# A change to a kernel

A Trainium2 kernel in Tile. Each change is traced through the code before it is run; then its result is given, and at the end why.

## The inputs

From the reference program:

~~~python
D_MODEL = 1024
BATCH = 1
SEQ = 1024
DEPTH = 2
HEAD_DIM = 64
N_MIXERS = 2
A_Q_HEADS = 16
A_KV_HEADS = 4
A_HALF_WINDOW = 128
B_GROUPS = ((128, 1), (512, 4), (2048, 16))
B_Q_HEADS = 8
B_KV_HEADS = 2
D_FF = -(-8 * D_MODEL // (3 * 256)) * 256
A_QKV = (A_Q_HEADS + 2 * A_KV_HEADS) * HEAD_DIM
B_QKV = len(B_GROUPS) * (B_Q_HEADS + 2 * B_KV_HEADS) * HEAD_DIM
A_OUT = A_Q_HEADS * HEAD_DIM
B_OUT = B_Q_HEADS * HEAD_DIM
N_A_LAYERS = (DEPTH + 1) // 2
N_B_LAYERS = DEPTH // 2
RMS_EPS = 1e-6
NEG = -1e30
kernel_name = "hybrid_window_dilated_alibi_encoder"
_drawn_inputs = setup_inputs
def setup_inputs(seed: int = 0) -> dict:
    key = jax.random.key(seed)
    ks = jax.random.split(key, 16)
    D = D_MODEL
    nrm = lambda k, shape, scale: jax.random.normal(k, shape, jnp.float32) * scale
    return {
        "x": nrm(ks[0], (BATCH, SEQ, D), 1.0),
        "c": nrm(ks[1], (BATCH, D), 1.0),
        "ada_w": nrm(ks[2], (DEPTH, D, 6 * D), 0.5 * D ** -0.5),
        "ada_b": nrm(ks[3], (DEPTH, 6 * D), 0.1),
        "norm_mix": 1.0 + nrm(ks[4], (DEPTH, D), 0.05),
        "norm_ffn": 1.0 + nrm(ks[5], (DEPTH, D), 0.05),
        "ffn_w_in": nrm(ks[6], (DEPTH, D, 2 * D_FF), D ** -0.5),
        "ffn_w_out": nrm(ks[7], (DEPTH, D_FF, D), D_FF ** -0.5),
        "a_w_in": nrm(ks[8], (N_A_LAYERS, D, A_QKV), D ** -0.5),
        "a_w_out": nrm(ks[9], (N_A_LAYERS, A_OUT, D), A_OUT ** -0.5),
        "a_sink": nrm(ks[10], (N_A_LAYERS, A_Q_HEADS), 0.5),
        "b_w_in": nrm(ks[11], (N_B_LAYERS, D, B_QKV), D ** -0.5),
        "b_w_out": nrm(ks[12], (N_B_LAYERS, B_OUT, D), B_OUT ** -0.5),
        "final_norm": 1.0 + nrm(ks[13], (D,), 0.05),
    }
def setup_inputs(seed=0):
    import zlib
    import numpy as np
    out = dict(_drawn_inputs(seed))
    spreads = {}
    factors = {'norm_mix': 5.23, 'a_sink': 64.0}
    for name, (base, spread) in spreads.items():
        noise = np.random.default_rng([zlib.crc32(name.encode()), seed]).standard_normal(out[name].shape)
        drawn = base * np.exp(spread * noise) if base else spread * noise
        out[name] = jnp.asarray(drawn.astype(out[name].dtype))
    for name, factor in factors.items():
        out[name] = (out[name] * factor).astype(out[name].dtype)
    return out
~~~

## The kernel

This version passes the check below. Parts that the changes do not touch are left out, as marked.

~~~python
from collections import deque
from contextlib import ExitStack
import concourse.bass as bass
import concourse.tile as tile
from concourse import mybir
F = mybir.dt.float32
R = mybir.dt.float32r
I32 = mybir.dt.int32
AF = mybir.ActivationFunctionType
ALU = mybir.AluOpType
AX = mybir.AxisListType
P = 128
D = 1024
KT = D // P
T = 1024
HT = 512
NF = 22
# ... lines 18 to 25 left out
V_NM, V_NF, V_FN, V_C, V_AB = 0, 16, 32, 40, 48
V_W = 144
N_FIRST = 6
# ... lines 29 to 31 left out
PRE_BUFS = 4, 1
PRE = (2,) * 14
PRE_LAG = 4
N_DVE = 5
A_BUFS = 2
RAW1 = 3
FILL_A = ((0, 1), (2, 1), (3, 6), (4.5, 6), (19, 62), (31, 120), (31.5, 121), (32, 136))
FILL_B = ((0, 38), (4, 47), (8, 56), (17, 76), (19, 81), (20, 98), (20.5, 98), (22, 100), (33, 143), (38, 158), (41.5, 192), (60, 214))
# ... lines 40 to 49 stand in the diff
WAITS = (0, 2, 2, 1)
FIRST_D = tuple((d, 1) for d in range(8))
N_MAX = max(n for _, n in FIRST_D)
def f32(ap):
    return ap.bitcast(F)
def halves(t):
    return slice(t * HT, (t + 1) * HT)
def head_rows(par):
    return slice(64 * par, 64 * par + 64), slice(64 - 64 * par, 128 - 64 * par)
def run(steps):
    for _ in steps:
        pass
class Trunk:
# ... lines 63 to 69 stand in the diff
        return self.tc.tile_pool(name=name, bufs=1, reuse_waits="tile")
    def psum(self, name):
        return self.tc.tile_pool(name=name, bufs=1, space=bass.MemoryType.PSUM, reuse_waits="tile")
    def setup(self):
        nc, ctx, a = self.nc, self.ctx, self.a
        self.const = ctx.enter_context(self.sb("const"))
        self.main = ctx.enter_context(self.sb("main"))
        self.psn = ctx.enter_context(self.psum("psn"))
        self.banks = deque([(self.psn, "d", 2)])
        self.wslots = deque([(self.main, 2)])
        self.norm_bank = self.bank
# ... lines 81 to 83 left out
        self.vec = c.tile([P, V_W], F, name="vec")
        self.ones = c.tile([P, P], F, name="ones")
        self.cond = c.tile([P, KT], F, name="cond")
        self.mod = c.tile([P, 2, 48], F, name="mod")
# ... lines 88 to 90 left out
        nc.sync.dma_start(self.vec, a["vec"])
        nc.vector.memset(self.ones, 1.0)
        nc.scalar.activation(self.cond, self.vec[:, V_C:V_C + KT], AF.Silu)
    def setup_late(self):
# ... lines 95 to 97 left out
        nc.gpsimd.tensor_scalar(self.sink[:, 1], self.sink[:, 0], -1.0, None, op0=ALU.mult)
    def ada_columns(self, layer, acc, tr, pool, cols):
        nc = self.nc
        n = acc.shape[1] // P
        nc.vector.transpose(tr, acc)
        red = pool.tile([P, 4 * n], F, name="ada_r", tag="ada_r", bufs=2)
        nc.vector.tensor_reduce(red, tr.rearrange("p (b j) -> p b j", j=32), axis=AX.X, op=ALU.add)
        yield
        ps = self.norm_bank()
        rv = red.rearrange("p (j b) -> p b j", b=4)
        for b in range(4):
            nc.tensor.matmul(ps[32 * b:32 * b + 32, 0:n], lhsT=self.cst[:, C_SEL:C_SEL + 32], rhs=rv[:, b], start=True, stop=True)
        bias = self.vec[:, V_AB + 48 * layer:V_AB + 48 * layer + 48]
        nc.vector.tensor_tensor(self.mod[:, layer, cols], ps[:, 0:n], bias[:, cols], op=ALU.add)
    def ada_gain(self, layer, j, k0, k1):
# ... lines 113 to 126 stand in the diff
                else:
                    nc.vector.scalar_tensor_tensor(acc, w, s, acc, op0=ALU.mult, op1=ALU.add)
# ... lines 129 to 153 stand in the diff
    def load_w(self, src, w):
        pool, n = self.raw[0]
        self.raw.rotate(1)
        raw = pool.tile([P, D], F, name="raw", tag="raw", bufs=n)
        self.nc.sync.dma_start(raw, src)
        self.split_w(w, raw)
        return w
    def fetch(self):
        key = self.plan.popleft()
        src = self.a[key[0]][key[1:]]
        pool, n = self.wslots[0]
        self.wslots.rotate(-1)
        self.ready.append((key, self.load_w(src, pool.tile([P, 2, D], R, name="w", tag="w", bufs=n))))
    def weight(self, *key):
        while len(self.ready) < len(self.wslots) and self.plan:
            self.fetch()
        got, w = self.ready.popleft()
# ... lines 171 to 177 stand in the diff
            nc.scalar.activation(ssq, x, AF.Square)
        else:
            tag, n = self.sq
            sq = pool.tile([P, HT], F, name="sq", tag=tag, bufs=n)
            nc.scalar.activation(sq, x, AF.Square)
            self.summed = nc.vector.tensor_tensor(ssq, ssq, sq, op=ALU.add).ins
    def rms(self, ssq, eng=None):
        nc = self.nc
        ps = self.norm_bank()
        for j in range(4):
            mm = nc.tensor.matmul(ps[:, j:j + 1], lhsT=ssq[:, j * P:(j + 1) * P], rhs=self.ones[:, 0:1], start=True, stop=True)
        self.norm_mm = [mm.ins]
        st = self.main.tile([P, 3, 4], F, name="st", tag="nst", bufs=2)
        v, y, t = st[:, 0], st[:, 1], st[:, 2]
        nc.scalar.activation(v, ps[:, 0:4], AF.Copy, bias=EPS, scale=1.0 / D)
        e = eng or nc.gpsimd
        e.tensor_scalar(y.bitcast(I32), v.bitcast(I32), -0.5, float(0x5F3759DF), op0=ALU.mult, op1=ALU.add)
        for _ in range(3):
            e.tensor_tensor(t, y, y, op=ALU.mult)
            if eng is nc.vector:
                e.scalar_tensor_tensor(t, t, -0.5, v, op0=ALU.mult, op1=ALU.mult)
                self.newton = e.scalar_tensor_tensor(y, t, 1.5, y, op0=ALU.add, op1=ALU.mult).ins
            else:
                e.tensor_tensor(t, t, v, op=ALU.mult)
                e.tensor_scalar(t, t, -0.5, 1.5, op0=ALU.mult, op1=ALU.add)
                e.tensor_tensor(y, y, t, op=ALU.mult)
        rb = self.norm_bank()
# ... lines 205 to 208 left out
    def htile(self, shape, dtype=R):
        return self.main.tile([P] + shape, dtype, name="h", tag="h", bufs=8)
    def modulate(self, x, k, rb, layer, j, pool, h, low="v"):
# ... lines 212 to 223 left out
        for _ in range(KT // 2):
# ... lines 225 to 227 left out
    def norm_half(self, xs, ssq, layer, j, pool, eng=None, lows="v" * KT):
# ... lines 229 to 233 left out
    def acc3(self, ps, w, x, first, last):
        mm = self.nc.tensor.matmul
        mm(ps, lhsT=w[0], rhs=x[0], start=first, stop=False)
        mm(ps, lhsT=w[0], rhs=x[1], start=False, stop=False)
        mm(ps, lhsT=w[1], rhs=x[0], start=False, stop=last)
    def project_steps(self, ps, w, h, n=KT):
# ... lines 240 to 244 left out
    def project(self, ps, w, h):
        run(self.project_steps(ps, w, h))
# ... lines 247 to 252 left out
    def weave(self, unit, first, second):
        got = None
        gens = deque(g for g in (second, first) if g is not None)
        n = 0
        while gens:
# ... lines 258 to 261 left out
            except StopIteration as e:
                if g is first:
                    got = e.value
# ... lines 265 to 267 left out
        return got
# ... lines 269 to 277 left out
    def fill_step(self):
        self.made += 1
        with ExitStack() as es:
            if len(self.marks) > self.look:
                es.enter_context(self.tc.issue_after(self.marks[-1 - self.look]))
            try:
                next(self.fill[0])
            except StopIteration:
                self.fill.popleft()
    def project_rows(self, ps, w, h, c):
        ws = [(v[:, 0, k], v[:, 1, k]) for v in w for k in range(v.shape[2])]
        for k in range(KT):
# ... lines 290 to 312 stand in the diff
        return pool.tile([P, HT], F, name="ps_d", tag=tag, bufs=n)
# ... lines 314 to 333 stand in the diff
            pss[gu, t] = self.bank()
        pair = [self.project_steps(pss[gu, t], ws[gu], h) for gu in range(2)]
        for _ in range(KT):
            for p in pair:
                next(p, None)
            yield
# ... lines 340 to 397 stand in the diff
        tiles = [att.tile([P, per, width], F, name="p", tag="p", bufs=np) for _ in range(4 // per)]
        pt = [p[:, g] for p in tiles for g in range(per)]
        for p in tiles if zero else ():
            nc.gpsimd.memset(p[:, :, zero], 0.0)
        for g in range(4):
# ... lines 403 to 405 left out
            self.marks.append(mm.ins)
            nc.vector.tensor_tensor_reduce(pt[g][:, lo:hi], ps[:, lo:hi], bias[g][:, lo:hi], -1.0,
                                           -NEG if sink is None else sink[1][:, g:g + 1],
                                           op0=ALU.add, op1=ALU.min, accum_out=n[:, g:g + 1])
            yield
        if sink is not None:
            st = att.tile([P, 2, 4], F, name="st", tag="st", bufs=6)
            e, r = st[:, 0], st[:, 1]
            nc.vector.tensor_tensor(e, sink[0], n, op=ALU.add)
# ... lines 415 to 419 left out
        nc.vector.tensor_tensor(l, l, e, op=ALU.add)
        nc.vector.reciprocal(r, l)
        for g in range(4):
            if g < 3:
                nc.vector.tensor_scalar(pt[g][:, lo:hi], pt[g][:, lo:hi], r[:, g:g + 1], None, op0=ALU.mult)
# ... lines 425 to 427 left out
    def weigh(self, psp, att, pt, chunks, out, low, par):
# ... lines 429 to 431 left out
        todo = []
# ... lines 433 to 448 left out
        for _ in range(WAITS[len(chunks)]):
# ... lines 450 to 457 left out
    def stack_q(self, ps, par, out, view=lambda ap: ap):
# ... lines 459 to 462 left out
    def bias_tiles(self, pool, dist, slopes, bufs, eng=None):
        bs = []
        for s in slopes:
            b = pool.tile([P, 384], F, name="bias", tag="bias", bufs=bufs)
            (eng or self.nc.gpsimd).tensor_scalar(b[:, 0:dist.shape[1]], dist, -s, None, op0=ALU.mult)
            bs.append(b)
        return bs
    def out_spill(self, t, d, ps, layer, x_src, x_dst, ssq, pool):
        nc = self.nc
        x = pool.tile([P, HT], F, name="xst", tag="t2", bufs=self.t2)
        nc.sync.dma_start(x, x_src[d, :, halves(t)])
        self.residual(x, ps, layer, 2, d)
        nc.sync.dma_start(x_dst[d], x)
        self.square(x, d, ssq, pool)
        got = self.att.tile([P, HT], F, name="xm", tag="q", bufs=16)
        nc.sync.dma_start(got, x_dst[d])
        return got
    def start(self):
# ... lines 481 to 483 left out
        self.kh = [att.tile([P, T], R, name=f"kh{i}") for i in range(4)]
        self.kl = [att.tile([P, T], R, name=f"kl{i}") for i in range(4)]
        self.vt = att.tile([P, 8, 4, P], R, name="vt")
        self.q = {}
        self.plan.extend(("a_w_q", 1, g) for g in range(4) if 6 + g >= N_FIRST)
        self.plan.extend(("a_w_k", j) for j in range(2))
        self.plan.extend(("a_w_q", p, g) for p in range(2) for g in range(4))
# ... lines 491 to 498 stand in the diff
        self.raw2 = self.raw2_es.enter_context(self.sb("raw2"))
        with self.sb("start") as st, self.sb("first") as sf, self.psum("ps_start") as psp:
            xs = [[], []]
            ssq1 = st.tile([P, HT], F, name="ssq1")
            def load_x(t, i):
                xs[t].append(self.htile([4, HT], F) if (t, i) == (1, 0) else st.tile([P, 4, HT], F, name="xs", tag="xs", bufs=2))
                for k in range(0, 4, 2):
                    nc.sync.dma_start(xs[t][i][:, k:k + 2], a["x"][4 * i + k:4 * i + k + 2, :, halves(t)].rearrange("k p q -> p k q"))
            def tiles(t):
                return [xs[t][k // 4][:, k % 4] for k in range(KT)]
            self.norm_bank = lambda: psp.tile([P, HT], F, name="ps_n", tag="n")
# ... lines 510 to 512 left out
            ssq = self.new_ssq(sf)
            for k in range(KT):
                self.square(tiles(0)[k], k, ssq, st)
            rb = self.rms(ssq, nc.vector)
            pss = [self.bank() for _ in range(2)] + [psp.tile([P, HT], F, name=f"ps{i}") for i in range(N_FIRST - 2)]
            h = [self.new_h()]
            wss, raws = [], []
            def load_ada(d0, n):
                ws = []
                for i in range(n):
                    w = self.htile([2 * D], F)
                    nc.sync.dma_start(w, a[f"ada_w0_{d0}"][:, 2 * i * D:2 * (i + 1) * D])
                    ws += [w[:, c:c + 2 * P * n] for c in range(0, 2 * D, 2 * P * n)]
                wss.append(ws)
                for d in range(d0, d0 + n):
                    raw = sf.tile([P, N_FIRST * P], F, name="raw1", tag="raw1", bufs=RAW1)
# ... lines 529 to 532 left out
            for ci, (d0, n) in enumerate(FIRST_D):
# ... lines 534 to 538 left out
                acc, acc2, pr = (sf.tile([P, 2 * P * N_MAX], F, name="acc0", tag=tag, bufs=A_BUFS)[:, 0:2 * P * n] for tag in ("acc0", "acc1", "acc2"))
# ... lines 540 to 567 left out
            for j in range(2):
                self.k_out_a(j, 0, pss[2 + j])
            for i in range(4, N_FIRST):
                self.q_out_a((i - 2) // 4, (i - 2) % 4, 0, pss[i])
            self.raw = deque([(self.main, 1), (self.raw2, 1)])
            with self.tc.issue_after(self.loaded):
                for _ in range(2):
                    self.fetch()
                load_x(1, 1)
            for k in range(KT):
                self.square(tiles(1)[k], k, ssq1, st)
            h.append(self.norm_half(tiles(1), ssq1, 0, 0, st, lows=LOWS["start"]))
        return h
    def k_out_a(self, j, t, ps):
        nc = self.nc
        for par in range(2):
            own, other = head_rows(par)
            hd = self.kh[2 * j + par]
            nc.scalar.activation(hd[own, halves(t)], ps[own], AF.Copy)
            nc.scalar.activation(hd[other, halves(t)], ps[own], AF.Copy)
            low = self.kl[2 * j + par]
            self.evac = nc.vector.tensor_tensor(low[own, halves(t)], ps[own], f32(hd[own, halves(t)]), op=ALU.subtract).ins
            nc.gpsimd.tensor_copy(low[other, halves(t)], f32(low[own, halves(t)]))
    def q_out_a(self, p, g, t, ps):
        for par in range(2):
            o = self.att.tile([P, HT], R, name="q", tag="q", bufs=16)
            self.stack_q(ps, par, o)
# ... lines 595 to 601 stand in the diff
        self.banks = deque([(self.psn, "d", 2)])
        self.wslots = deque([(self.main, 2)])
        self.norm_bank = self.bank
        kh, kl, vt, q = self.kh, self.kl, self.vt, self.q
        x_mid = self.dram.tile([KT, P, HT], F, name="x_mid_a")
        def k_tile(j, t):
            ps = self.bank()
            self.project(ps, self.weight("a_w_k", j), h[t])
            self.k_out_a(j, t, ps)
        def v_tile(w, tb):
            ps = self.bank()[:, 0:256]
            self.project_rows(ps, w, h[tb // 4], slice((tb % 4) * P, (tb % 4) * P + P))
            pv = ps.rearrange("p (h d) -> p h d", d=64)
            nc.scalar.activation(vt[:, tb, :, 0:64], pv, AF.Copy)
            self.evac = nc.vector.tensor_tensor(vt[:, tb, :, 64:128], pv, f32(vt[:, tb, :, 0:64]), op=ALU.subtract).ins
        def q_tile(p, g, t):
            ps = self.bank()
            yield from self.project_steps(ps, self.weight("a_w_q", p, g), h[t])
            self.q_out_a(p, g, t, ps)
        with self.raw2_es, sb("pre_w") as prew, sb("pre") as pre:
            self.norm_bank = lambda: psp.tile([P, HT], F, name="ps_n", tag="o", bufs=2)
            self.banks += [(psp, tag, 2) for tag in BANKS_A]
            bg = self.ada_steps(0, (2, 3, 4), pre, *PRE_BUFS)
            self.ada_pe = PRE_PE
            w = prew.tile([P, 3, KT, 256], R, name="wv")[:, 0:2]
            todo = deque(PRE)
            done = []
            def step():
                done.append(self.evac)
                with ExitStack() as s:
                    if len(done) > PRE_LAG:
                        s.enter_context(self.tc.issue_after(done[-1 - PRE_LAG]))
                    for _ in range(todo.popleft()):
                        next(bg, None)
# ... lines 636 to 652 left out
        self.banks = deque([(self.psn, "d", 2)])
        self.norm_bank = self.bank
        wp, wk = (es.enter_context(sb(n)) for n in ("probs_a", "work_a"))
        self.raw = deque([(self.main, 1)])
        dist = wp.tile([P, 384], F, name="dist")
        nc.sync.dma_start(dist, a["dist"][:, 0:384])
        def first(hd, b, bias):
# ... lines 660 to 680 left out
        def out_0(d):
            ps = self.bank()
            yield from out_proj(ps, d, oTs[0])
            if d == 0:
                spill["ssq"] = self.new_ssq(wk)
                spill["x"] = []
            spill["x"].append(self.out_spill(0, d, ps, layer, x_src, x_mid, spill["ssq"], wk))
            if d == KT - 1:
                spill["h"] = self.norm_half(spill["x"], spill["ssq"], layer, 1, wk)
# ... lines 690 to 692 left out
        pend = deque()
        for i, (t, hd, b) in enumerate(units):
            if i % 16 == 0:
                oTs.append([[self.htile([4, HT]) for _ in range(2)] for _ in range(2)])
# ... lines 697 to 702 left out
            pt = self.weave(i, first(hd, b, bias), second(*pend.popleft()) if len(pend) > 1 else None)
            pend.append((hd, b, pt, oTs[t]))
        while self.fill:
            self.fill_step()
        while pend:
# ... lines 708 to 714 stand in the diff
            nc.sync.dma_start(self.xs[0][k], x_mid[k])
        self.ffn_more()
        ssq = self.new_ssq(self.pool)
        for d in range(KT):
            ps = self.bank()
            run(out_proj(ps, d, oTs[1]))
            x = self.xs[1][d]
            nc.sync.dma_start(x, x_src[d, :, halves(1)])
# ... lines 723 to 732 stand in the diff
            self.plan.extend(("b_w_q", 2, g) for g in range(4))
        self.plan.extend([("b_w_k", 1)] * 2 + [("b_w_q", 1, g) for g in range(4)])
# ... lines 735 to 743 stand in the diff
        dram = self.dram
        vd = dram.tile([T, 3, 2, P], F, name="vd")
        qd = dram.tile([3, 4, 2, P, T], F, name="qd")
        od = [None, dram.tile([P, 4, T], F, name="od1"), dram.tile([P, 4, 2, HT], F, name="od2")]
        sd = [[dram.tile([2, 64, 64], F, name=f"sd{t}_{i}") for i in range(3)] for t in range(2)]
        ad = [[dram.tile([8, HT], F, name=f"ad{t}_{i}") for i in range(3)] for t in range(2)]
        es = ExitStack()
        psp = es.enter_context(self.psum("psb"))
        self.banks = deque([(self.psn, "d", 2)])
        self.wslots = deque([(self.main, 2)])
        self.norm_bank = self.bank
        kp = es.enter_context(sb("att_b"))
        self.raw = deque([(self.main, 1), (kp, 1)])
# ... lines 757 to 767 left out
        def part(gi, t, ap):
            if gi == 0:
                return ap[:, halves(t)]
# ... lines 771 to 786 left out
        def v_tile(w, tb, pool):
# ... lines 788 to 792 left out
            nc.vector.tensor_tensor(vs[:, :, 64:128], pv, f32(vs[:, :, 0:64]), op=ALU.subtract)
            nc.sync.dma_start(vd[tb * P:(tb + 1) * P].rearrange("p g h d -> p (g h) d"), f32(vs))
        def q_tile(gi, g, t):
            ps = self.bank()
            yield from self.project_steps(ps, self.weight("b_w_q", gi, g), h[t])
            for par in range(2):
                o = kp.tile([P, HT], R, name="qo", tag="qo", bufs=3)
                n = (1, 4, 16)[gi]
                self.stack_q(ps, par, o if gi == 0 else o.rearrange("p (r i) -> p r i", r=n), view(gi))
                nc.sync.dma_start(qd[gi, g, par, :, halves(t)], f32(o))
        self.banks += [(psp, tag, 2) for tag in BANKS_B]
        with sb("pre_b") as pre:
            raws = [pre.tile([P, 768], F, name="rawv", tag="rawv", bufs=4) for _ in range(4)]
            w = []
            for t in range(2):
                run(k_tile(2, t))
# ... lines 809 to 811 left out
                for g in range(4):
                    run(q_tile(2, g, t))
                    if t == 0:
                        w.append(pre.tile([P, 2, 768], R, name=f"wv{g}"))
                        self.split_w(w[g], raws[g])
                if t == 0:
                    w = [x.rearrange("p s (k f) -> p s k f", f=384) for x in w]
# ... lines 819 to 825 stand in the diff
            src = vd[:, gi, kv]
            if gi == 0:
                nc.sync.dma_start(f32(v[:, 1:8]), src[64:T - 64].rearrange("(c p) d -> p c d", p=P))
                nc.sync.dma_start(f32(v[0:64, 0]), src[T - 64:T] if t else src[0:64])
                nc.gpsimd.memset(f32(v[64:128, 0]), 0.0)
# ... lines 831 to 838 left out
        def first(gi, kv, u, q2, bias, v):
            kh, kl = ks[gi]
            lo, hi, k0, bo, zero = 0, 256, 0, 0, None
            if gi == 0:
                lo, hi = (64 if u == 0 else 0), (192 if u == 7 else 256)
                k0 = u * P - 64
                chunks = [(lo, v[:, u], P), (P, v[:, (u + 1) % 8], P)]
                zero = slice(192, 256) if u == 7 else None
            elif gi == 1:
# ... lines 848 to 850 left out
                chunks = [(j * P, v[:, u // 2 * 2 + j], P) for j in range(2)]
                zero = slice(0, 64) if u % 2 else slice(192, 256)
            else:
                hi, k0 = P, u * P
                chunks = [(0, v[:, u], P)]
# ... lines 856 to 896 left out
        def alphas(t):
# ... lines 898 to 900 left out
            wt = wk.tile([64, 3, 64], F, name="wt", tag="wt", bufs=1)
# ... lines 902 to 921 left out
        def out_load(t, i):
            if t == 0:
                x = self.htile([2, 2, HT], F)
                got = [x[:, 0], x[:, 1]]
            else:
                got = [tile2(wk, *c) for c in (("q2", 2), ("pp", 3))[i:i + 1] * 2]
# ... lines 928 to 934 left out
        def combine_load(t, i):
            got = out_load(t, i)
            rest = (("p", 3),) * 3 if t == 1 and i == 0 else (("pp", 3), ("v", 2), ("v", 2))
# ... lines 938 to 942 left out
        def combine(t, i, got):
# ... lines 944 to 946 left out
            for j in range(2):
                g = 2 * i + j
                o2, o3, *al = (x[:, j] for x in got)
                s, w2, w3 = (wk.tile([P, HT], F, name=n, tag="t2", bufs=self.t2) for n in ("s", "w2", "w3"))
# ... lines 951 to 991 left out
        got = {}
        for i, (gi, kv, u) in enumerate(units):
# ... lines 994 to 1008 left out
            pend.append((gi, kv, u) + self.weave(i, first(gi, kv, u, q2, bias, v), second(*pend.popleft()) if len(pend) > 1 else None))
# ... lines 1010 to 1014 left out
            elif i == 33:
                stat_out(0, 0)
                alphas(0)
                got[0] = combine_load(0, 0)
            elif i in (35, 37):
                combine(0, (i - 35) // 2, got[0])
                if i == 35:
                    got[0] = combine_load(0, 1)
# ... lines 1023 to 1026 left out
        stat_out(0, 1)
        alphas(1)
        got = [combine_load(1, 0)]
        while pend:
            run(second(*pend.popleft()))
        got.append(combine_load(1, 1))
# ... lines 1033 to 1045 stand in the diff
            ps = self.bank()
            run(out_proj(ps, d, oTs[1]))
            x = self.xs[1][d]
            nc.sync.dma_start(x, x_src[d, :, halves(1)])
# ... lines 1050 to 1057 stand in the diff
        if self.layers[0] == 0:
            h = self.start()
        else:
            h = self.start_plain()
        x_src = a["x"]
        for n, layer in enumerate(self.layers):
            early = (self.layer_a if layer == 0 else self.layer_b)(h, x_src)
            last = n == len(self.layers) - 1
            h, self.ys = [], []
            x_src = None if last else self.dram.tile([KT, P, T], F, name="xd")
            def finish(t, ssq):
                if last:
                    rb = self.rms(ssq, nc.vector if t else None)
                    self.ys += [lambda k=k, rb=rb: final(t, k, rb) for k in range(KT)]
                    if t == 1:
                        with self.tc.issue_after(self.newton):
                            for y in self.ys:
                                y()
                else:
                    h.append(self.norm_half(self.xs[t], ssq, self.layers[n + 1], 0, self.pool, nc.vector, "v" * KT if t else LOWS["b_start"]))
                    for k in range(KT):
                        nc.sync.dma_start(x_src[k, :, halves(t)], self.xs[t][k])
            def final(t, k, rb):
# ... lines 1081 to 1087 stand in the diff
        nc, a = self.nc, self.a
        self.plan_b()
        self.setup_late()
        h = []
        with self.sb("startp") as st:
            run(self.ada_steps(1, range(6), st))
            for t in range(2):
                ssq = self.new_ssq(st)
                xs = [st.tile([P, HT], F, name=f"xs{t}_{k}") for k in range(KT)]
                for k in range(KT):
                    nc.sync.dma_start(xs[k], a["x"][k, :, halves(t)])
                    self.square(xs[k], k, ssq, st)
                h.append(self.norm_half(xs, ssq, 1, 0, st))
# ... lines 1101 to 1114 left out
def _arrays(np, i):
    c = np.ascontiguousarray
    def cols(w, idx):
# ... lines 1118 to 1165 left out
~~~

## The check

Each version is built for the chip and then run in the instruction-level simulator with its race detector on. The run must end, and the outputs must be finite and agree with the reference within bounds. A version can fail by a data race, a semaphore race, a deadlock, NaN or inf, wrong values, a read of memory that it has not written, or a refusal by the build. The simulator fills memory that was never written with NaN and refuses most reads of bytes that still belong to an earlier tile. Tile gives a tile its slot at its first write; tiles of one tag take their slots in the order in which the code first writes them, while other ready work may be reordered; a deadlock over slots is found when the kernel is built.

## Change 1, to the kernel above

~~~diff
--- before.py
+++ after.py
@@ -40,10 +40,13 @@
 BANKS_A, BANKS_B = "", "to"
 COMB = "vvvpvp", "vvpvvv"
 LOOK_A, LOOK_B = 3, 4
-EARLY_A = 3
-ORDER_A = "x0 raw act act2 wo aux t2 x1"
-ORDER_B = "t2 raw act act2 aux x0 wo x1"
-FFN_T2, FFN_SQ = 3, 2
+EARLY = 2
+ORDER_A = "x0 raw act wo aux t2 x1 w4 hx"
+ORDER_B = "t2 raw act aux x0 wo x1 w4 hx"
+FFN_T2 = 4
+SUMS = 2
+ACTS = 4
+BG_STEPS = 12
 LAST_N = 0, 0, 0, 0, 1, 1, 1, 2
 SUMS_AT = 2, 5
 LOWS = dict(start="pppvpppv", a_half1="vpvvpvvp", b_start="ppppvvvv", b_half0="vvvvpppp", b_half1="vvvpvvvp")
@@ -63,7 +66,7 @@
     def __init__(self, ctx, tc, a, out, layers=(0, 1)):
         self.tc, self.nc, self.a, self.out, self.layers = tc, tc.nc, a, out, layers
         self.ctx = ctx
-        self.t2, self.sq = 3, ("t2", 3)
+        self.t2, self.sq, self.ssq = 3, ("t2", 3), ("ssq", 1)
         self.plan, self.ready = deque(), deque()
         self.ada_pe = False
     def sb(self, name):
@@ -113,14 +116,14 @@
         off = (V_NF if j else V_NM) + 8 * layer
         self.nc.vector.scalar_tensor_tensor(self.gain[:, layer, j, k0:k1], self.mod[:, layer, 24 * j + 8 + k0:24 * j + 8 + k1], 1.0,
                                             self.vec[:, off + k0:off + k1], op0=ALU.add, op1=ALU.mult)
-    def ada_steps(self, layer, chunks, pool, bufs=2, abufs=1):
+    def ada_steps(self, layer, chunks, pool, bufs=2, abufs=1, width=D):
         nc = self.nc
         rest = iter(())
-        for c in chunks:
-            acc = pool.tile([P, D], F, name="ada_acc", tag="ada_acc", bufs=abufs)
+        for c0 in [c * D + e for c in chunks for e in range(0, D, width)]:
+            acc = pool.tile([P, width], F, name="ada_acc", tag="ada_acc", bufs=abufs)
             for k in range(KT):
-                w = pool.tile([P, D], F, name="ada_w", tag="ada_w", bufs=bufs)
-                nc.sync.dma_start(w, self.a["ada_w"][layer, k * P:(k + 1) * P, c * D:(c + 1) * D])
+                w = pool.tile([P, width], F, name="ada_w", tag="ada_w", bufs=bufs)
+                nc.sync.dma_start(w, self.a["ada_w"][layer, k * P:(k + 1) * P, c0:c0 + width])
                 s = self.cond[:, k:k + 1]
                 if k == 0:
                     nc.vector.tensor_scalar(acc, w, s, None, op0=ALU.mult)
@@ -129,25 +132,25 @@
                 if k == ADA_LATE:
                     run(rest)
                 yield
-            rest = self.ada_end(layer, c, acc, pool, bufs)
+            rest = self.ada_end(layer, c0 // P, acc, pool, bufs)
             next(rest)
             yield
         run(rest)
-    def ada_end(self, layer, c, acc, pool, bufs):
+    def ada_end(self, layer, j0, acc, pool, bufs):
+        n = acc.shape[1] // P
+        cols = slice(j0, j0 + n)
         if self.ada_pe:
             yield
             ps = self.norm_bank()
-            for j in range(KT):
+            for j in range(n):
                 self.nc.tensor.matmul(ps[:, j:j + 1], lhsT=acc[:, j * P:(j + 1) * P], rhs=self.ones[:, 0:1], start=True, stop=True)
-            cols = slice(8 * c, 8 * c + 8)
-            self.nc.vector.tensor_tensor(self.mod[:, layer, cols], ps[:, 0:KT], self.vec[:, V_AB + 48 * layer:V_AB + 48 * layer + 48][:, cols], op=ALU.add)
-            if c in (1, 4):
-                self.ada_gain(layer, c // 3, 0, KT)
-            return
-        tr = pool.tile([P, D], F, name="ada_t", tag="ada_w", bufs=bufs)
-        yield from self.ada_columns(layer, acc, tr, pool, slice(8 * c, 8 * c + 8))
+            self.nc.vector.tensor_tensor(self.mod[:, layer, cols], ps[:, 0:n], self.vec[:, V_AB + 48 * layer:V_AB + 48 * layer + 48][:, cols], op=ALU.add)
+        else:
+            tr = pool.tile([P, n * P], F, name="ada_t", tag="ada_w", bufs=bufs)
+            yield from self.ada_columns(layer, acc, tr, pool, cols)
+        c = j0 // 8
         if c in (1, 4):
-            self.ada_gain(layer, c // 3, 0, KT)
+            self.ada_gain(layer, c // 3, j0 % 8, j0 % 8 + n)
     def split_w(self, w, raw):
         self.nc.scalar.activation(w[:, 0], raw, AF.Copy)
         self.nc.gpsimd.tensor_tensor(w[:, 1], raw, f32(w[:, 0]), op=ALU.subtract)
@@ -171,7 +174,8 @@
         assert got == key, (got, key)
         return w
     def new_ssq(self, pool):
-        return pool.tile([P, HT], F, name="ssq", tag="ssq", bufs=1)
+        tag, n = self.ssq
+        return pool.tile([P, HT], F, name="ssq", tag=tag, bufs=n)
     def square(self, x, k, ssq, pool):
         nc = self.nc
         if k == 0:
@@ -290,23 +294,23 @@
             self.acc3(ps, (h[k][0][:, c], h[k][1][:, c]), ws[k], k == 0, k == KT - 1)
     def residual(self, x, ps, layer, c, d):
         self.nc.vector.scalar_tensor_tensor(x, ps, self.mod[:, layer, c * 8 + d:c * 8 + d + 1], x, op0=ALU.mult, op1=ALU.add)
-    def ffn_begin(self, layer, name, n_act, order):
-        self.layer, self.n_act = layer, n_act
+    def ffn_begin(self, layer, name, order):
+        self.layer = layer
         self.fes = ExitStack()
         pools = {n: self.fes.enter_context(self.sb(n + "_" + name)) for n in order.split()}
-        self.pool, praw, self.pact, self.pact2, self.paux, px0, self.pwo, px1 = (pools[n] for n in ("t2", "raw", "act", "act2", "aux", "x0", "wo", "x1"))
+        self.pool, praw, self.pact, self.paux, px0, self.pwo, px1, self.pw4, self.phx = (pools[n] for n in ("t2", "raw", "act", "aux", "x0", "wo", "x1", "w4", "hx"))
         self.psf = self.fes.enter_context(self.psum("psf_" + name))
-        self.t2, self.sq = FFN_T2, ("sq", FFN_SQ)
-        self.raw = deque([(self.main, 1), (praw, 1)])
+        self.t2, self.sq, self.ssq = FFN_T2, ("t2", FFN_T2), ("sum", SUMS)
+        self.raw = deque([(self.main, 1), (praw, 2), (praw, 2)])
         self.wslots = deque([(self.main, 2)])
-        self.banks = deque([(self.psf, "d", 6)])
+        self.banks = deque([(self.psf, "b", 6), (self.psf, "b", 6), (self.psf, "b", 6), (self.psn, "d", 2)])
         self.norm_bank = lambda: self.psn.tile([P, HT], F, name="ps_d", tag="d", bufs=2)
         self.xs = [[pool.tile([P, HT], F, name=f"x{t}_{k}") for k in range(KT)] for t, pool in enumerate((px0, px1))]
         self.hf = [None, None]
-        self.acts, self.wos = {}, {}
+        self.acts = {}
         self.bg = None
     def ffn_more(self):
-        self.wslots = deque([(self.main, 2)] * 2 + [(self.paux, 1)])
+        self.wslots = deque([(self.main, 2)] * 2)
     def bank(self):
         pool, tag, n = self.banks[0]
         self.banks.rotate(-1)
@@ -314,20 +318,20 @@
     def step(self):
         if self.bg is not None:
             next(self.bg, None)
-    def act_tile(self, f):
-        if f not in self.acts:
-            pool, n = (self.pact2, 1) if f % self.n_act == 3 else (self.pact, 3)
-            self.acts[f] = pool.tile([P, 2, T], R, name="act", tag="act", bufs=n)
-        return self.acts[f]
+    def act_tile(self, f, t):
+        if (f, t) not in self.acts:
+            self.acts[f, t] = self.pact.tile([P, 2, HT], R, name="act", tag="act", bufs=ACTS)
+        return self.acts[f, t]
+    def split_act(self, f, t, u):
+        act = self.act_tile(f, t)
+        self.nc.scalar.activation(act[:, 0], u, AF.Copy)
+        self.nc.vector.tensor_tensor(act[:, 1], u, f32(act[:, 0]), op=ALU.subtract)
     def swiglu(self, f, t, gate, up):
         nc = self.nc
-        act = self.act_tile(f)
         s = self.pool.tile([P, HT], F, name="silu", tag="t2", bufs=self.t2)
         nc.scalar.activation(s, gate, AF.Silu)
-        u = self.pool.tile([P, HT], F, name="u", tag="t2", bufs=self.t2)
-        nc.vector.tensor_tensor(u, s, up, op=ALU.mult)
-        nc.scalar.activation(act[:, 0, halves(t)], u, AF.Copy)
-        nc.vector.tensor_tensor(act[:, 1, halves(t)], u, f32(act[:, 0, halves(t)]), op=ALU.subtract)
+        nc.vector.tensor_tensor(up, s, up, op=ALU.mult)
+        self.split_act(f, t, up)
     def up_steps(self, layer, f, h, pss, t):
         ws = [self.weight("ffn_w_in", layer, f, gu) for gu in range(2)]
         for gu in range(2):
@@ -340,58 +344,167 @@
     def up_early(self, layer, spill):
         spill["up"] = {}
         yield from self.up_steps(layer, 0, spill["h"], spill["up"], 0)
-    def up(self, f, ts=(0, 1)):
+    def up(self, f, t):
         pss = {}
-        if len(ts) == 1:
-            run(self.up_steps(self.layer, f, self.hf[ts[0]], pss, ts[0]))
-        else:
-            for gu in range(2):
-                w = self.weight("ffn_w_in", self.layer, f, gu)
-                for t in ts:
-                    pss[gu, t] = ps = self.bank()
-                    self.project(ps, w, self.hf[t])
-                    self.step()
-        for t in ts:
-            self.swiglu(f, t, pss[0, t], pss[1, t])
-        if 1 in ts:
-            self.wos[f] = self.pwo.tile([P, 2, D], R, name="wo", tag="wo", bufs=3)
-            self.load_w(self.a["ffn_w_out"][self.layer, f * P:(f + 1) * P, :], self.wos[f])
-    def down(self, fs, finish=None):
+        run(self.up_steps(self.layer, f, self.hf[t], pss, t))
+        self.swiglu(f, t, pss[0, t], pss[1, t])
+    def joined(self, h):
+        x = self.pool.tile([P, HT], F, name="hj", tag="t2", bufs=self.t2)
+        self.nc.vector.tensor_tensor(x, f32(h[0]), f32(h[1]), op=ALU.add)
+        return x
+    def split_h(self, h, x):
+        self.nc.scalar.activation(h[0], x, AF.Copy)
+        self.nc.vector.tensor_tensor(h[1], x, f32(h[0]), op=ALU.subtract)
+    def h_sums(self):
+        nc = self.nc
+        h0, h1 = self.hf
+        n = KT // 2
+        v = nc.vector.tensor_tensor
+        ts = {}
+        for i in (1, 2, 4):
+            tiles = [self.phx.tile([P, 2, 2, HT], R, name="hx", tag="hx", bufs=6) for _ in range(2)]
+            ts[i] = [(x[:, j, 0], x[:, j, 1]) for x in tiles for j in range(2)]
+        for k in range(n):
+            x, y = self.joined(h0[k]), self.joined(h1[k])
+            v(y, y, x, op=ALU.subtract)
+            self.split_h(ts[1][k], y)
+            x = self.joined(h1[k + n])
+            v(x, x, y, op=ALU.subtract)
+            self.split_h(ts[2][k], x)
+            y = self.joined(h0[k + n])
+            v(y, y, x, op=ALU.subtract)
+            self.split_h(ts[4][k], y)
+        self.hb = {"11": h0[:n], "21": h0[n:], "22": h1[n:], 1: ts[1], 2: ts[2], 4: ts[4]}
+    def h_last(self):
+        nc = self.nc
+        v = nc.vector.tensor_tensor
+        n = KT // 2
+        h1 = self.hf[1]
+        for k in range(n):
+            x, y = self.joined(h1[k + n]), self.joined(h1[k])
+            v(x, x, y, op=ALU.subtract)
+            self.split_h(h1[k], x)
+        self.hb[3] = h1[:n]
+    def seven(self, f, gu, use):
+        nc = self.nc
+        v = nc.vector.tensor_tensor
+        r = []
+        for i in range(2):
+            pool, n = self.raw[0]
+            self.raw.rotate(1)
+            r.append(pool.tile([P, D], F, name="raw", tag="raw", bufs=n))
+            nc.sync.dma_start(r[i], self.a["ffn_w_in"][self.layer, f + i, gu])
+        (a11, a12), (a21, a22) = ((x[:, 0:HT], x[:, HT:D]) for x in r)
+        def wt():
+            return self.main.tile([P, 2, D], R, name="w", tag="w", bufs=2)
+        w1 = wt()
+        self.split_w(w1, r[0])
+        w4 = self.pw4.tile([P, 2, HT], R, name="w4", tag="w4", bufs=2)
+        self.split_w(w4, a22)
+        v(a11, a11, a21, op=ALU.subtract)
+        v(a21, a21, a22, op=ALU.add)
+        v(a22, a22, a11, op=ALU.subtract)
+        v(a12, a12, a22, op=ALU.subtract)
+        w2 = wt()
+        self.split_w(w2, r[1])
+        w3 = wt()
+        self.split_w(w3, r[0])
+        def product(w, c, b):
+            ps = self.psf.tile([P, HT], F, name="ps_b", tag="b", bufs=6)
+            for k in range(KT // 2):
+                cc = slice(c * HT + k * P, c * HT + k * P + P)
+                self.acc3(ps, (w[:, 0, cc], w[:, 1, cc]), self.hb[b][k], k == 0, k == KT // 2 - 1)
+            return ps
+        def room():
+            return self.pool.tile([P, HT], F, name="sum", tag="sum", bufs=SUMS)
+        u = room()
+        nc.scalar.activation(u, product(w1, 0, "11"), AF.Copy)
+        c11 = product(w1, 1, "21")
+        v(c11, c11, u, op=ALU.add)
+        use(0, 0, c11)
+        v(u, product(w2, 1, 2), u, op=ALU.add)
+        p5 = product(w2, 0, 1)
+        u4 = room()
+        v(u4, p5, u, op=ALU.add)
+        c12 = product(w3, 1, "22")
+        v(c12, c12, u4, op=ALU.add)
+        use(0, 1, c12)
+        v(u, product(w3, 0, 3), u, op=ALU.add)
+        v(p5, p5, u, op=ALU.add)
+        use(1, 1, p5)
+        c21 = product(w4, 0, 4)
+        v(c21, c21, u, op=ALU.add)
+        use(1, 0, c21)
+    def gates(self, f):
+        got = {}
+        def use(i, t, ps):
+            got[i, t] = s = self.pool.tile([P, HT], F, name="silu", tag="t2", bufs=self.t2)
+            self.nc.scalar.activation(s, ps, AF.Silu)
+        self.seven(f, 0, use)
+        return got
+    def ups(self, f, got):
+        def use(i, t, ps):
+            self.nc.vector.tensor_tensor(ps, ps, got[i, t], op=ALU.mult)
+            self.split_act(f + i, t, ps)
+        self.seven(f, 1, use)
+    def load_wo(self, f, e, pool, tag, bufs):
+        pr, n = self.raw[0]
+        self.raw.rotate(1)
+        raw = pr.tile([P, D], F, name="raw", tag="raw", bufs=n)
+        self.nc.sync.dma_start(raw.rearrange("p (i d) -> p i d", i=2),
+                               self.a["ffn_w_out"][self.layer, f * P:(f + 2) * P, e * HT:(e + 1) * HT].rearrange("(i p) d -> p i d", p=P))
+        w = pool.tile([P, 2, D], R, name="w" if tag == "w" else "wo", tag=tag, bufs=bufs)
+        self.split_w(w, raw)
+        return w
+    def down_tile(self, f, wo, t, d):
+        ps = self.bank()
+        for i in range(2):
+            c = slice(i * HT + d % 4 * P, i * HT + d % 4 * P + P)
+            act = self.acts[f + i, t]
+            self.acc3(ps, (wo[:, 0, c], wo[:, 1, c]), (act[:, 0], act[:, 1]), i == 0, i == 1)
+        self.residual(self.xs[t][d], ps, self.layer, 5, d)
+    def down(self, f):
+        for e in range(2):
+            wo = self.load_wo(f, e, self.pwo, "wo", 1)
+            for t in range(2):
+                for d in range(4 * e, 4 * e + 4):
+                    self.down_tile(f, wo, t, d)
+    def down_last(self, f, finish):
+        wos = [self.load_wo(f, 0, self.pwo, "wo", 1), self.load_wo(f, 1, self.main, "w", 2)]
         for t in range(2):
-            ssq = self.new_ssq(self.pool) if finish else None
+            ssq = self.new_ssq(self.pool)
             for d in range(KT):
-                dd = slice(d * P, (d + 1) * P)
-                ps = self.bank()
                 with ExitStack() as es:
-                    if finish and t == 1 and d in SUMS_AT:
+                    if t == 1 and d in SUMS_AT:
                         es.enter_context(self.tc.issue_after(self.norm_mm[SUMS_AT.index(d)]))
-                    for f in fs:
-                        act, wo = self.acts[f], self.wos[f]
-                        self.acc3(ps, (wo[:, 0, dd], wo[:, 1, dd]), (act[:, 0, halves(t)], act[:, 1, halves(t)]), f == fs[0], f == fs[-1])
-                self.residual(self.xs[t][d], ps, self.layer, 5, d)
-                if finish:
-                    self.square(self.xs[t][d], d, ssq, self.pool)
-                    with self.tc.issue_after(self.summed):
-                        for y in self.ys[:LAST_N[d]]:
-                            y()
-                    del self.ys[:LAST_N[d]]
-            if finish:
-                if t == 1:
-                    self.norm_bank = self.bank
-                finish(t, ssq)
+                    self.down_tile(f, wos[d // 4], t, d)
+                self.square(self.xs[t][d], d, ssq, self.pool)
+                with self.tc.issue_after(self.summed):
+                    for y in self.ys[:LAST_N[d]]:
+                        y()
+                del self.ys[:LAST_N[d]]
+            if t == 1:
+                self.norm_bank = self.bank
+            finish(t, ssq)
     def plan_up(self, layer, *fs):
         self.plan.extend(("ffn_w_in", layer, f, gu) for f in fs for gu in range(2))
     def ffn(self, early, finish):
-        todo = []
-        blocks = [[0]] + [[f, f + 1] for f in range(1, NF - 3, 2)] + [[NF - 3, NF - 2, NF - 1]]
-        prev = None
-        for blk in blocks:
-            for i, f in enumerate(blk):
-                self.up(f, (1,) if f < early else (0, 1))
-                if i == 0 and prev:
-                    self.down(prev)
-            prev = blk
-        self.down(prev, finish)
+        self.h_sums()
+        for f in range(early):
+            self.up(f, 1)
+        self.h_last()
+        self.banks = deque([(self.psn, "d", 2)])
+        for f in range(0, early - 2, 2):
+            self.down(f)
+        for f in range(early, NF, 2):
+            got = self.gates(f)
+            self.down(f - 2)
+            self.ups(f, got)
+            for _ in range(BG_STEPS):
+                self.step()
+        run(self.bg or ())
+        self.banks = deque([(self.psf, "b", 6), (self.psf, "b", 6), (self.psf, "b", 6), (self.psn, "d", 2)])
+        self.down_last(NF - 2, finish)
     def probs(self, psp, att, qs, kh, kl, lo, hi, bias, sink, n, l, width, bufs, zero=None):
         nc = self.nc
         per, np = bufs
@@ -491,8 +604,8 @@
         self.plan.extend(("a_w_out", d) for d in range(KT))
         self.plan_up(0, 0)
         self.plan.extend(("a_w_out", d) for d in range(KT))
-        self.plan_up(0, *range(1, EARLY_A))
-        self.plan_up(0, *range(NF))
+        self.plan_up(0, *range(1, EARLY))
+        self.plan_up(0, *range(EARLY))
         if 1 in self.layers:
             self.plan_b()
         self.raw2_es = ExitStack()
@@ -595,7 +708,7 @@
             self.q[(p, g, par, t)] = o
     def layer_a(self, h, x_src):
         nc, a, sb = self.nc, self.a, self.sb
-        self.t2, self.sq = 4, ("t2", 4)
+        self.t2, self.sq, self.ssq = 4, ("t2", 4), ("ssq", 1)
         layer = 0
         es = ExitStack()
         psp = es.enter_context(self.psum("psa"))
@@ -708,7 +821,7 @@
             run(second(*pend.popleft()))
         es.close()
         self.kqv.close()
-        self.ffn_begin(layer, "a", 3, ORDER_A)
+        self.ffn_begin(layer, "a", ORDER_A)
         self.hf[0] = spill["h"]
         self.swiglu(0, 0, *(spill["up"][gu, 0] for gu in range(2)))
         for k in range(KT):
@@ -723,10 +836,10 @@
             self.residual(x, ps, layer, 2, d)
             self.square(x, d, ssq, self.pool)
         self.hf[1] = self.norm_half(self.xs[1], ssq, layer, 1, self.pool, lows=LOWS["a_half1"])
-        for f in range(1, EARLY_A):
-            self.up(f, (0,))
-        run(self.ada_steps(0, (5,), self.paux))
-        return EARLY_A
+        for f in range(1, EARLY):
+            self.up(f, 0)
+        run(self.ada_steps(0, (5,), self.paux, 1, width=HT))
+        return EARLY
     def plan_b(self):
         for t in range(2):
             self.plan.append(("b_w_k", 2))
@@ -735,9 +848,9 @@
         self.plan.extend([("b_w_q", 0, g) for g in range(4)] + [("b_w_k", 0)] * 2)
         self.plan.extend([("b_w_q", gi, g) for gi in (1, 0) for g in range(4)])
         self.plan.extend(("b_w_out", d) for d in range(4))
-        self.plan_up(1, 0, 1, 2)
+        self.plan_up(1, *range(EARLY))
         self.plan.extend(("b_w_out", d) for d in range(4))
-        self.plan_up(1, 3, *range(NF))
+        self.plan_up(1, *range(EARLY))
     def layer_b(self, h, x_src):
         nc, a, sb = self.nc, self.a, self.sb
         layer = 1
@@ -819,7 +932,7 @@
                 for tb in range(4 * t, 4 * t + 4):
                     v_tile(w, tb, pre)
         self.banks = deque([(self.psn, "d", 2)])
-        self.t2, self.sq = 3, ("t2", 3)
+        self.t2, self.sq, self.ssq = 3, ("t2", 3), ("ssq", 1)
         wk = es.enter_context(sb("work_b"))
         def v_load(gi, kv, t):
             v = wk.tile([P, 8, P], R, name="v", tag="v", bufs=2)
@@ -1033,13 +1146,13 @@
         for i in range(2):
             combine(1, i, got[i])
         es.close()
-        self.ffn_begin(layer, "b", 4, ORDER_B)
+        self.ffn_begin(layer, "b", ORDER_B)
         self.hf[0] = spill["h"]
         self.swiglu(0, 0, *(spill["up"][gu, 0] for gu in range(2)))
         for k in range(KT):
             nc.sync.dma_start(self.xs[0][k], spill["x"][k])
-        for f in (1, 2):
-            self.up(f, (0,))
+        for f in range(1, EARLY):
+            self.up(f, 0)
         self.ffn_more()
         ssq = self.new_ssq(self.pool)
         for d in range(KT):
@@ -1050,8 +1163,7 @@
             self.residual(x, ps, layer, 2, d)
             self.square(x, d, ssq, self.pool)
         self.hf[1] = self.norm_half(self.xs[1], ssq, layer, 1, self.pool, nc.vector, LOWS["b_half1"])
-        self.up(3, (0,))
-        return 4
+        return EARLY
     def run(self):
         nc, a = self.nc, self.a
         self.setup()
@@ -1081,7 +1193,7 @@
                 x = self.xs[t][k]
                 nc.vector.scalar_tensor_tensor(x, x, self.vec[:, V_FN + k:V_FN + k + 1], rb, op0=ALU.mult, op1=ALU.mult)
                 nc.sync.dma_start(self.out[k, :, halves(t)], x)
-            self.bg = None if last else self.ada_steps(self.layers[n + 1], (1, 0, 2, 3, 4, 5), self.paux)
+            self.bg = None if last else self.ada_steps(self.layers[n + 1], (1, 0, 2, 3, 4, 5), self.paux, 1, width=HT)
             self.ffn(early, finish)
             self.fes.close()
     def start_plain(self):
~~~

### Trace

1. Hunks in order.
- Constants: `EARLY = 2`, `FFN_T2 = 4`, `SUMS = 2`, `ACTS = 4`, `BG_STEPS`; the orders drop `act2` and add `w4 hx`.
- `__init__`, `new_ssq`: the ssq tag comes from `self.ssq`.
- `ada_steps`/`ada_end`: chunks of `width` columns, `cols` from `j0`, gain by parts.
- `ffn_begin`: pools, raw rotation of three, banks `b` (6) and `d` (2).
- `ffn_more`: two wslots, both `(main, 2)`.
- `act_tile`, `split_act`, `swiglu`: acts per (f, t); the product is written in PSUM.
- `h_sums`, `h_last`, `seven`, `gates`, `ups`: seven products for each 2x2 block.
- `load_wo`, `down*`, `ffn`: two f rows per down pass.
- Plans and layer calls: early count 2; background ada in halves.

2. Algebra. Is `seven` a correct 2x2 product? Rows are f and f+1; columns are k 0..3 and 4..7. `v(a11, a11, a21, subtract)` gives S3=A11-A21, then a21=S1=A21+A22, a22=A22-S3=S2=S1-A11, a12=A12-S2=S4. `w1` is split before these, so it holds A11, A12; `w4` holds the original A22; `w2`=(S1,S2); `w3`=(S3,S4).
In `h_sums`, T1=B12-B11, T2=B22-T1, and the third is B21-T2, negative of the usual T4. `h_last` gives T3=B22-B12.
C11=A11B11+A12B21. u becomes P1+S2T2; u4=u+S1T1; C12=u4+S4B22; u+=S3T3; C22=S1T1+u; C21=u+A22(B21-T2). Signs and `use` indices (0,0),(0,1),(1,1),(1,0) all match. P5 stays in PSUM after being read for u4 and is then updated in place. Correct.

3. Does `h_last` destroy anything still needed? It writes `h1[k]` for k=0..3. "22" is `h1[n:]`, untouched. The plain readers of h1[:4] are `self.up(f, 1)` for f=0,1, before `self.h_last()`; tracked WAR holds. The three `hx` groups take 2 tiles each, 6 tiles in 6 slots, each with four (hi, lo) pairs; all are written for k=0..3 before use.

4. Operand legality. `v(c11, c11, u)`, `v(u4, p5, u)`, `tensor_tensor(up, s, up)` and `split_act` each have one PSUM input, which the Trainium skill's PSUM page allows, and the outputs in PSUM are fp32. GpSimd appears only in `split_w`, on SBUF. Matmul operands in `acc3` are R tiles written through activation, subtraction or `split_w`. Each product fills 512 fp32, one bank, with start on k=0 and stop on k=3. `psf` 6 plus `psn` 2 is 8 banks.

5. w slots: three `wt()` per `seven` in 2 slots. `w3` is split in the code before `product(w1, ...)` reads w1. Is that a cycle? P1 and P2 need w1, h and banks, none of which waits on w3; PE work may pass the waiting split, so w1 is released.

6. A tighter case: prefetch. After `ffn_more`, `len(self.wslots)` is 2. Layer A then asks for 8 `a_w_out`, 2 for f=1, 4 for f=0,1: 14 calls. At the 14th, `ready` holds one entry and `plan` still has plan_b, so `("b_w_k", 2)` is fetched and keeps one w slot through the whole FFN, its reader lying beyond FFN's result.
Does this hang `seven`? One slot remains: w1 releases after P1,P2; w2 then is split and releases after P6,P5; w3 next, P3 and P7. Each needs only the earlier one. This requires a freed slot to be given to any tile; slots come from a free pool. The passing `start` agrees: h[0] keeps h slots while eight ada tiles of that tag cycle through. `load_wo(f, 1, self.main, "w", 2)` also gets the free slot. Slow, no cycle. In layer B the plan is empty by then.

7. raw: main 1, `raw` pool 2, rotated main, praw, praw. Gates take two, `down` two, ups two. `wo1` may wait for gates' r[0], released after w3's split, which depends only on P5 and P6. No cycle.

8. t2: four silus from `gates` fill all 4 slots until `ups`. Between them `down` uses none, and `residual` writes xs. `ups` takes none and frees them. `h_sums` allocates four per k, each consumed in turn. `sum`: u and u4 per call, 2 slots; ssq uses that tag only outside the loop or after it.

9. acts: (0,0),(1,0),(0,1),(1,1) fill 4 slots. f=2: `gates(2)`, `down(0)`, `ups(2)` writes new tiles after the old ones are read. Middle f=10: `down(8)` precedes `ups(10)`. Last f=20: `down(18)`, `ups(20)`, then `down_last(20)` covers 20 and 21. `range(0, early - 2, 2)` is empty. All 22 rows are used once. wo column `i*HT + d%4*P` matches the load `(i p) d -> p i d` of half e, and `wos[d // 4]`.

10. ada halves: width 512, n=4, `j0 = c0//128` is 0,4,...,44. `tr` gives 16 blocks of 32, `red` 16 columns, ps 0:4. c=1 gives gain part 0, c=4 part 1, with k0 0 or 4: correct. In the `ada_pe` branch the old acc (1 slot) is read after the next acc's first write in the code; the matmuls depend only on the old acc, so it drains. `run(self.bg or ())` finishes mod before `down_last` calls `finish`. Chunk 5 of layer 0 runs in `layer_a` before any `residual(..., 5, d)`.

11. Plans. Layer A: f0 by `up_early`, a_w_out, f1, then f0,f1 for t=1. Layer B: f0,f1 for t=0, b_w_out, then f0,f1. `plan_up` orders match the `weight` assertion.

12. Space in bytes. main: h 65536, w 16384, raw 4096: 86016. FFN: t2 8192, sum 4096, raw 8192, act 16384, aux 4224, x0 16384, wo 8192, x1 16384, w4 8192, hx 49152: 139392. Sum 225408 of 229376 (224 KiB), leaving 3968. Printed const items (vec 576, ones 512, mod 384, cond 32, st 128) come to 1632; `cst`, gain, sink and any tile in lines 205-208 are left out.
Against about 208 KiB this would fail, but the old layer A sum is 86016 + 12288+4096+24576+8192+20736+16384+24576+16384 = 213248 before const, and it builds, so that reserve is not binding here. The total cannot be closed exactly; about 2.3 KiB is left for hidden constants. Correction to any firm pass: this stays a risk of refusal.

13. `down_last`: `issue_after` now also wraps the residual, but it adds edges only on the engine of the named matmul, PE. `finish(0)` allocates h tiles after all readers of hf[0]. No fault.

14. Weighing: values, slots and orders close. The riskiest access is w3's write into w1's slot with `b_w_k` parked; each of w1, w2 and w3 needing only the earlier one closes it, together with free-pool slots. The remaining danger is the SBUF total, whose hidden part is small. The forecast is that the check passes, with a build refusal for space second and a slot deadlock third.

Verdict before the run: it passes the check (chance of passing: 75 in 100).

### Result

The version passed the check. It also gave the right result on a Trainium2 chip.

## Why change 1 passed

A near version deadlocked:

~~~text
DeadlockException: Deadlock detected!
Tile act_14538 (needed by I-14539, InstActivation from kernel.py::329) is waiting for a slot of tag 'act' (without tag= or offset=, a tile's tag is its name) of pool 'act_b' (bufs=4); all of that tag's slots are held by act_13980, act_14054, act_14120, act_14414.
Tile ps_d_14759 (needed by I-14760, InstMatmult from kernel.py::240) is waiting for a slot of tag 'd' of pool 'psn' (bufs=2); all of that tag's slots are held by ps_d_14552, ps_d_14679.
[cut]
~~~

From that version to this one (the hunks that bear on the fault; 9 others are left out):

~~~diff
--- before.py
+++ after.py
@@ -41,11 +41,11 @@
 COMB = "vvvpvp", "vvpvvv"
 LOOK_A, LOOK_B = 3, 4
-EARLY_A, EARLY_B = 2, 4
+EARLY = 2
 ORDER_A = "x0 raw act wo aux t2 x1 w4 hx"
 ORDER_B = "t2 raw act aux x0 wo x1 w4 hx"
 FFN_T2 = 4
-SNAPS = 2
+SUMS = 2
 ACTS = 4
-BG_STEPS = 10
+BG_STEPS = 12
 LAST_N = 0, 0, 0, 0, 1, 1, 1, 2
 SUMS_AT = 2, 5
@@ -851,7 +849,7 @@
         self.plan.extend([("b_w_q", gi, g) for gi in (1, 0) for g in range(4)])
         self.plan.extend(("b_w_out", d) for d in range(4))
-        self.plan_up(1, 0, 1, 2)
+        self.plan_up(1, *range(EARLY))
         self.plan.extend(("b_w_out", d) for d in range(4))
-        self.plan_up(1, 3, *range(EARLY_B))
+        self.plan_up(1, *range(EARLY))
     def layer_b(self, h, x_src):
         nc, a, sb = self.nc, self.a, self.sb
@@ -1154,5 +1152,5 @@
         for k in range(KT):
             nc.sync.dma_start(self.xs[0][k], spill["x"][k])
-        for f in (1, 2):
+        for f in range(1, EARLY):
             self.up(f, 0)
         self.ffn_more()
@@ -1166,6 +1164,5 @@
             self.square(x, d, ssq, self.pool)
         self.hf[1] = self.norm_half(self.xs[1], ssq, layer, 1, self.pool, nc.vector, LOWS["b_half1"])
-        self.up(3, 0)
-        return EARLY_B
+        return EARLY
     def run(self):
         nc, a = self.nc, self.a
~~~

The place most likely to break is the `act` tag. Each tile now covers one half, so before the first `down` the code writes `early` tiles for half 0 in the layer and `early` more in `for f in range(early): self.up(f, 1)`. The first `down(0)` comes only inside the later loop, and it reads (0,0), (1,0), (0,1) and (1,1). With `EARLY = 2` that is 2 + 2 = 4 tiles, exactly `ACTS = 4`. From then on, `down(f - 2)` frees four before `ups(f, got)` writes four.

The near version had `EARLY_B = 4`: `for f in (1, 2)`, `self.up(3, 0)` and f=0 wrote four half-0 tiles. The message shows all four `act_b` slots held by act_13980, act_14054, act_14120 and act_14414, likely those four. act_14538, likely (0,1), is a fifth. The readers that would free a slot are in `down(0)`, later in the code; those of half 0 do not read (0,1), but they need a PSUM bank. `ps_d_14759` is likely the first of these banks, and the two `d` slots it waits for are likely held by `up` results whose own `act` tile has no slot.

The kernel before the change returned 4 safely, because its act tiles were `[P, 2, T]`, holding both halves, in 3 + 1 slots. The rule, that a slot is freed only after its tile's readers, comes from the code and the message. The deadlock was found while building, so nothing of it reached a chip.

The trace in hindsight. Step 9 decided it: "(0,0),(1,0),(0,1),(1,1) fill 4 slots", recounted as 2 × 2.

Step 4, "GpSimd appears only in `split_w`": true of the added lines alone; `rms` under `finish(0)` in the last layer also uses `nc.gpsimd`, on SBUF.

Step 7, "depends only on P5 and P6": in layer B both `w` slots are free, so w3 takes w1's slot and waits for P1 and P2.

Step 10, "the matmuls depend only on the old acc": they also need an `o` slot from `self.norm_bank()`; whether that branch runs rests on `PRE_PE`, left out.

The new sums of step 12 recount exactly, but its old layer A sum does not hold. That layer called `ffn_begin(layer, "a", 3, ORDER_A)`, and `f % self.n_act == 3` is never true with 3, so `act2` held no tile there. Without its 8192 the sum is 205056, below about 208 KiB, and does not show that the reserve is not binding; the pass, with 225408, shows that. The pass also settles its hidden const bytes and the parked `b_w_k` of step 6, which assumed any freed slot serves.

To carry over. When a tile is cut into per-half tiles, count the tiles of its tag written before the first reader that frees one, over both halves and in each layer, and compare that count with `bufs`.
